# A change to a kernel

A Trainium2 kernel in Tile for eight cores. Each change is traced through the code before it is run; then its result is given, and at the end why.

## The inputs

From the reference program:

~~~python
D_MODEL = 1024
BATCH = 1
SEQ = 256
DEPTH = 2
CHUNK = 64
N_EVEN = (DEPTH + 1) // 2
N_ODD = DEPTH // 2
CONV_DIM = D_MODEL // 2
SHORT_CONV_K = 3
HGRN_WIDTH = D_MODEL // 2
HGRN_HEAD_DIM = 128
HGRN_HEADS = HGRN_WIDTH // HGRN_HEAD_DIM
IN_SPLITS = [CONV_DIM, 2 * CONV_DIM, 3 * CONV_DIM,
             3 * CONV_DIM + HGRN_WIDTH, 3 * CONV_DIM + 2 * HGRN_WIDTH,
             3 * CONV_DIM + 3 * HGRN_WIDTH]
IN_PROJ_DIM = 3 * CONV_DIM + 4 * HGRN_WIDTH
CONF_K = 31
D_FF = 2816
N_EXPERTS = 8
TOP_K = 2
D_FF_EXPERT = 3584
EPS = 1e-6
kernel_name = "hybrid_shortconv_hgrn2_conformer_moe"
_drawn_inputs = setup_float32
def setup_float32(seed: int = 0) -> dict:
    key = jax.random.key(0)
    ks = jax.random.split(key, 32)
    D = D_MODEL
    nrm = lambda k, shape, fan_in: jax.random.normal(k, shape, jnp.float32) * (fan_in ** -0.5)
    gain = lambda k, shape: 1.0 + 0.02 * jax.random.normal(k, shape, jnp.float32)
    small = lambda k, shape: 0.01 * jax.random.normal(k, shape, jnp.float32)
    return {
        'x': jax.random.normal(ks[0], (BATCH, SEQ, D), jnp.float32),
        'ev_norm_mix': gain(ks[1], (N_EVEN, D)),
        'ev_w_in': nrm(ks[2], (N_EVEN, D, IN_PROJ_DIM), D),
        'ev_conv_w': nrm(ks[3], (N_EVEN, SHORT_CONV_K, CONV_DIM), SHORT_CONV_K),
        'hgrn_lower_bounds': 0.1 * jax.random.normal(ks[4], (DEPTH + 1, HGRN_WIDTH), jnp.float32),
        'ev_gnorm': gain(ks[5], (N_EVEN, HGRN_HEAD_DIM)),
        'ev_w_out': nrm(ks[6], (N_EVEN, D, D), D),
        'ev_norm_ffn': gain(ks[7], (N_EVEN, D)),
        'ev_ffn_w1': nrm(ks[8], (N_EVEN, D, D_FF), D),
        'ev_ffn_w3': nrm(ks[9], (N_EVEN, D, D_FF), D),
        'ev_ffn_w2': nrm(ks[10], (N_EVEN, D_FF, D), D_FF),
        'od_norm_mix': gain(ks[11], (N_ODD, D)),
        'od_w_pw1': nrm(ks[12], (N_ODD, D, 2 * D), D),
        'od_b_pw1': small(ks[13], (N_ODD, 2 * D)),
        'od_w_dw': nrm(ks[14], (N_ODD, CONF_K, D), CONF_K),
        'od_b_dw': small(ks[15], (N_ODD, D)),
        'od_ln_g': gain(ks[16], (N_ODD, D)),
        'od_ln_b': small(ks[17], (N_ODD, D)),
        'od_w_pw2': nrm(ks[18], (N_ODD, D, D), D),
        'od_b_pw2': small(ks[19], (N_ODD, D)),
        'od_norm_ffn': gain(ks[20], (N_ODD, D)),
        'od_router': nrm(ks[21], (N_ODD, D, N_EXPERTS), D),
        'od_moe_w1': nrm(ks[22], (N_ODD, N_EXPERTS, D, D_FF_EXPERT), D),
        'od_moe_w3': nrm(ks[23], (N_ODD, N_EXPERTS, D, D_FF_EXPERT), D),
        'od_moe_w2': nrm(ks[24], (N_ODD, N_EXPERTS, D_FF_EXPERT, D), D_FF_EXPERT),
        'final_norm': gain(ks[25], (D,)),
    }
def setup_float32(seed=0):
    import zlib
    import numpy as np
    out = dict(_drawn_inputs(seed))
    spreads = {}
    factors = {'ev_norm_ffn': 2.796,
     'od_b_pw1': 26.824,
     'od_b_dw': 3.247,
     'od_ln_b': 38.491,
     'od_b_pw2': 5.549,
     'od_norm_ffn': 2.941,
     'final_norm': 22.2,
     'od_ln_g': 2.863,
     'ev_gnorm': 2.939}
    for name, (base, spread) in spreads.items():
        noise = np.random.default_rng([zlib.crc32(name.encode()), seed]).standard_normal(out[name].shape)
        drawn = base * np.exp(spread * noise) if base else spread * noise
        out[name] = __import__('jax').numpy.asarray(drawn.astype(out[name].dtype))
    for name, factor in factors.items():
        out[name] = (out[name] * factor).astype(out[name].dtype)
    return out
def setup_inputs():
    return {k: jnp.asarray(v).astype(jnp.bfloat16) for k, v in setup_float32(0).items()}
~~~

## The kernel

This version passes the check below.

~~~python
from concourse import mybir
import concourse.bass as bass
S8 = ("core_a", "core_b", "hbm")
F32 = mybir.dt.float32
F16 = mybir.dt.float16
BF16 = mybir.dt.bfloat16
I32 = mybir.dt.int32
AF = mybir.ActivationFunctionType
OP = mybir.AluOpType
EPS = 1e-6
def input_shard_spec():
    return {
        "ev_w_out": (None, None, S8),
        "ev_ffn_w1": (None, None, S8),
        "ev_ffn_w3": (None, None, S8),
        "ev_ffn_w2": (None, S8, None),
        "od_moe_w1": (None, S8, None, None),
        "od_moe_w3": (None, S8, None, None),
        "od_moe_w2": (None, S8, None, None),
    }
def kernel(tc, ins, outs):
    nc = tc.nc
    G = [list(range(8))]
    V, A, P, T, SP = nc.vector, nc.scalar, nc.gpsimd, nc.tensor, nc.sync
    pid = nc.partition_id()
    head = pid // 2
    G0, G1, G2, G3, G4 = 1, 1, 1, 8, 9
    def mm(out, lhsT, rhs, start, stop, **kw):
        return T.matmul(out, lhsT=lhsT, rhs=rhs, start=start, stop=stop, **kw)
    with (
        tc.sbuf_pool(name="sb", bufs=1) as sb,
        tc.psum_pool(name="ps", bufs=8) as pp,
    ):
        class Region:
            def __init__(self, base, size):
                self.base, self.size, self.cur = base, size, 0
            def at(self, off, size):
                return Region(self.base + off, size)
            def __call__(self, shape, dt, name):
                n = 1
                for d in shape[1:]:
                    n *= d
                n = (n * mybir.dt.size(dt) + 31) // 32 * 32
                assert self.cur + n <= self.size, (name, self.cur, n, self.size)
                t = sb.tile(list(shape), dt, name=name, offset=self.base + self.cur)
                self.cur += n
                return t
        HT = 3584
        rA = Region(0, 32 * HT)
        rB = Region(32 * HT, 57344)
        rH = Region(172032, 16384)
        rK = Region(188416, 212800 - 188416)
        rS1 = rA.at(16 * HT, 16 * HT)
        rF, rC = rA.at(28 * HT, 2 * HT), rA.at(30 * HT, 2 * HT)
        rX = rH.at(0, 16384)
        q0, q1, q2, q3 = (rB.at(14336 * i, 14336) for i in range(4))
        home = {}
        for reg, names in (
            (q0, "w13 wo xo"), (q1, "w2f pw1 Yg"), (q2, "dg Pf uT"), (q3, "H1 sqh Pr up cv Cg"),
            (rF, "zz0 zz1 st ss pr"), (rC, "Rh Rht zc sc_ tc_"),
            (rK, "wr wrb yT h1s h1o h2s H2 nbg iota ltri"),
            (rH, "pw2"), (rX, "xt onesf maskf"),
        ):
            for n in names.split():
                home[n] = reg
        cur = [rS1]
        def AL(shape, dt, name):
            return home.get(name, cur[0])(shape, dt, name)
        def bank(name, dt=F32):
            return pp.tile([128, 512 if dt == F32 else 1024], dt, tag="b", name=name)
        xt = AL([128, 2, 1024], BF16, "xt")
        for t in range(2):
            SP.dma_start(out=xt[:, t, :], in_=ins["x"][0, 128 * t:128 * t + 128, :])
        Vg = rX([128, 128], BF16, "Vg")
        V.memset(Vg[:], 0.0)
        A.dma_start(out=Vg[0:8, :], in_=ins["ev_norm_mix"][0].rearrange("(k p) -> k p", p=128))
        A.preload_act_table_set("natural_log_exp_and_others")
        identf = rK([128, 128], F32, "identf")
        P.memset(identf[:], 1.0)
        P.affine_select(out=identf[:], in_=identf[:], pattern=[[1, 128]], compare_op=OP.is_equal, fill=0.0, base=0, channel_multiplier=-1)
        identb = rK([128, 128], BF16, "identb")
        V.tensor_copy(identb[:], identf[:])
        ident16 = rK([128, 128], F16, "ident16")
        V.tensor_copy(ident16[:], identf[:])
        ones = rK([128, 128], BF16, "ones")
        V.memset(ones[:], 1.0)
        onesm = rK([128, 128], BF16, "onesm")
        V.memset(onesm[:], 1.0 / 1024)
        onesf = AL([128, 256], F32, "onesf")
        V.memset(onesf[:], 1.0)
        epst = rK([128, 1], F32, "epst")
        V.memset(epst[:], EPS)
        maskf = AL([128, 384], F32, "maskf")
        P.memset(maskf[:], 1.0)
        for c0, n, in ((0, 256), (256, 128)):
            P.affine_select(out=maskf[:, c0:c0 + n], in_=maskf[:, c0:c0 + n], pattern=[[1, n]], compare_op=OP.is_ge, fill=0.0, base=0, channel_multiplier=-1)
        warmb = bank("warmb")
        def warm(n, after):
            with tc.issue_after(after.ins):
                for _ in range(n):
                    mm(warmb[:].rearrange("p (a b) -> p a b", a=4), ones[:], ones[:].unsqueeze(1).broadcast_to([128, 4, 128]), True, True)
        def rstd(out, ss, n, tmp):
            A.activation(tmp, ss, AF.Ln, bias=epst[0:tmp.shape[0], :], scale=1.0 / n)
            return A.activation(out, tmp, AF.Exp, scale=-0.5)
        def sigm(out, z, tmp, scale=1.0, negbias=0.0):
            A.activation(tmp, z, AF.Exp, scale=-scale, bias=negbias)
            A.activation(tmp, tmp, AF.Ln, bias=1.0)
            A.activation(out, tmp, AF.Exp, scale=-1.0)
        for _ in range(6):
            mm(warmb[:].rearrange("p (a b) -> p a b", a=4), ones[:], ones[:].unsqueeze(1).broadcast_to([128, 4, 128]), True, True)
        Vr = rX([128, 128], BF16, "Vr")
        V.memset(Vr[:], 0.0)
        A.dma_start(out=Vr[98:101, :], in_=ins["hgrn_lower_bounds"][:, bass.ds(head * 128, 128)])
        A.dma_start(out=Vr[101:102, 64:128], in_=ins["ev_gnorm"][:, bass.ds((pid % 2) * 64, 64)])
        A.dma_start(out=Vr[102:105, 0:64], in_=ins["ev_conv_w"][0, :, bass.ds(pid * 64, 64)])
        Vq = rX([128, 128], BF16, "Vq")
        V.memset(Vq[:], 0.0)
        for i, n in enumerate(["ev_norm_ffn", "od_norm_mix", "od_ln_g", "od_ln_b", "od_b_pw2", "od_norm_ffn"]):
            P.dma_start(out=Vq[8 * i + 8:8 * i + 16, :], in_=ins[n][0].rearrange("(k p) -> k p", p=128))
        P.dma_start(out=Vq[56:64, :], in_=ins["final_norm"][:].rearrange("(k p) -> k p", p=128))
        P.dma_start(out=Vq[64:95, :], in_=ins["od_w_dw"][0, :, bass.ds(pid * 128, 128)])
        P.dma_start(out=Vq[95:96, :], in_=ins["od_b_dw"][:, bass.ds(pid * 128, 128)])
        P.dma_start(out=Vq[96:97, :], in_=ins["od_b_pw1"][:, bass.ds(pid * 128, 128)])
        P.dma_start(out=Vq[97:98, :], in_=ins["od_b_pw1"][:, bass.ds(pid * 128 + 1024, 128)])
        win = ins["ev_w_in"][0]
        def wload(t, off, n):
            SP.dma_start(out=t, in_=win[:, bass.ds(off, n)].rearrange("(k p) n -> p k n", p=128))
        wf = AL([128, 8, 128], BF16, "wf")
        wload(wf[:], head * 128 + 2048, 128)
        wq = AL([128, 8, 128], BF16, "wq")
        wload(wq[:], head * 128 + 1536, 128)
        wi = AL([128, 8, 128], BF16, "wi")
        wload(wi[:, :, 0:64], pid * 64 + 2624 - (pid % 2) * 128, 64)
        wload(wi[:, :, 64:128], pid * 64 + 2560, 64)
        wac = AL([128, 8, 128], BF16, "wac")
        wload(wac[:, :, 0:64], pid * 64, 64)
        wload(wac[:, :, 64:128], pid * 64 + 1024, 64)
        wbg = AL([128, 8, 128], BF16, "wbg")
        wload(wbg[:, :, 0:64], pid * 64 + 512, 64)
        wload(wbg[:, :, 64:128], pid * 64 + 3072, 64)
        bulk = []
        gates = []
        def bload(out, in_):
            d = SP.dma_start(out=out, in_=in_)
            sync = mybir.DependencyInfo(mybir.DependencyClass.Sync, mybir.DependencyReason.DATA)
            if bulk:
                tc.add_manual_dep(d.ins, bulk[-1].ins.name, mybir.DependencyInfo(mybir.DependencyClass.NoSync, mybir.DependencyReason.DATA), reason="bulk order")
            if len(bulk) >= 3:
                tc.add_manual_dep(d.ins, bulk[-3].ins.name, sync, reason="bulk window")
            while gates:
                tc.add_manual_dep(d.ins, gates.pop().ins.name, sync, reason="bulk gate")
            bulk.append(d)
        wo = AL([128, 8, 128], BF16, "wo")
        for h in range(2):
            bload(wo[64 * h:64 * h + 64], ins["ev_w_out"][0, 512 * h:512 * h + 512, :].rearrange("(r p) n -> p r n", p=64))
        w13 = AL([128, 8, 2, 352], BF16, "w13")
        for j, n in enumerate(["ev_ffn_w1", "ev_ffn_w3"]):
            bload(w13[:, :, j, :], ins[n][0].rearrange("(k p) n -> p k n", p=128))
        w2f = AL([128, 3, 1024], BF16, "w2f")
        bload(w2f[:, 0:2, :], ins["ev_ffn_w2"][0, 0:256, :].rearrange("(k p) n -> p k n", p=128))
        bload(w2f[0:96, 2, :], ins["ev_ffn_w2"][0, 256:352, :])
        W13 = {}
        W2 = [None] * 28
        w2t = {}
        def wpiece(q, w, kp):
            t = rA.at((8 * q + 4 * w + kp) * HT, HT)([128, 2, 896], BF16, f"wm{q}{w}{kp}")
            src = ins["od_moe_w3" if w else "od_moe_w1"][0, 0]
            bload(t[:], src[256 * kp:256 * kp + 256, 896 * q:896 * q + 896].rearrange("(k p) n -> p k n", p=128))
            for k in range(2):
                W13[q, w, 2 * kp + k] = t[:, k, :]
        def w2piece(q, a):
            if a == 0:
                w2t[q] = rB.at(14336 * q, 14336)([128, 7, 1024], BF16, f"wm2{q}")
            n = 1 if a > 3 and q == 3 else min(2, 7 - a)
            f = 7 * q + a
            bload(w2t[q][:, a:a + n, :], ins["od_moe_w2"][0, 0][128 * f:128 * f + 128 * n, :].rearrange("(k p) n -> p k n", p=128))
            for c in range(n):
                W2[f + c] = w2t[q][:, a + c, :]
        todo = []
        for kind, q in (("13", 0), ("13", 1), ("2", 0), ("13", 2), ("2", 1), ("13", 3), ("2", 2), ("2", 3)):
            if kind == "13":
                todo += [(wpiece, (q, w, kp)) for w in range(2) for kp in range(4)]
            else:
                todo += [(w2piece, (q, a)) for a in ((0, 2, 4, 5, 6) if q == 3 else (0, 2, 4, 6))]
        def wpieces(n):
            for _ in range(n):
                fn, args = todo.pop(0)
                fn(*args)
        wpieces(1)
        xg = AL([128, 8, 256], F16, "xg")
        pv = bank("pv", BF16)
        T.transpose(pv[:, 0:128], Vg[:], identb[:])
        gm = rK([128, 8], F32, "gm")
        x_ = V.tensor_copy(gm[:], pv[:, 0:8])
        dgx = [AL([128, 128], F32, f"dgx{t}") for t in range(2)]
        junk = AL([128, 1024], BF16, "junk")
        sx = rK([128, 2], F32, "sx")
        for t in range(2):
            A.activation(junk[:], xt[:, t, :], AF.Square, accum_out=sx[:, t:t + 1])
        rx = rK([128, 2], F32, "rx")
        rstd(rx[:], sx[:], 1024, sx[:])
        for kb in range(2):
            pt = bank("pt", BF16)
            for kk in range(4):
                for t in range(2):
                    T.transpose(pt[:, kk * 256 + t * 128:kk * 256 + t * 128 + 128], xt[:, t, (kb * 4 + kk) * 128:(kb * 4 + kk) * 128 + 128], identb[:])
            for kk in range(4):
                k = kb * 4 + kk
                if k == 6:
                    for t in range(2):
                        with tc.issue_after(x_.ins):
                            x_ = V.tensor_scalar_mul(dgx[t][:], identf[:], rx[:, t:t + 1])
                with tc.issue_after(x_.ins):
                    x_ = V.tensor_scalar_mul(xg[:, k, :], pt[:, kk * 256:kk * 256 + 256], gm[:, k:k + 1])
        pv = bank("pv", BF16)
        T.transpose(pv[:, 0:128], Vr[:], identb[:])
        VS = rK([128, 128], F32, "VS")
        xo = AL([128, 2, 128], BF16, "xo")
        def proj(w, name):
            p = bank(name)
            for k in range(8):
                mm(p[:, 0:256], w[:, k, :], xg[:, k, :], k == 0, k == 7)
            return p
        pR = bank("pR")
        pf = bank("pf")
        for k in range(4):
            mm(pf[:, 0:256], wf[:, k, :], xg[:, k, :], k == 0, False)
        for t in range(2):
            mm(pR[:, 128 * t:128 * t + 128], onesf[:, 0:128], dgx[t][:], True, True)
        for k in range(4, 8):
            mm(pf[:, 0:256], wf[:, k, :], xg[:, k, :], False, k == 7)
        Rb_ = AL([128, 256], F32, "Rb_")
        A.activation(Rb_[:], pR[:, 0:256], AF.Copy)
        Rb = Rb_[:]
        psc = bank("psc")
        with tc.issue_after(x_.ins):
            v_ = V.tensor_copy(VS[:], pv[:, 0:128])
        R2 = AL([128, 256], F32, "R2")
        P.tensor_tensor(out=R2[0:64, :], in0=Rb[0:64, :], in1=Rb[0:64, :], op=OP.mult)
        lbm = rK([128, 1], F32, "lbm")
        V.tensor_tensor(out=lbm[:], in0=VS[:, 98:99], in1=VS[:, 99:100], op=OP.max)
        V.tensor_tensor(out=lbm[:], in0=lbm[:], in1=VS[:, 100:101], op=OP.max)
        lbe = rK([128, 3], F32, "lbe")
        lbe_ = V.tensor_scalar(out=lbe[:], in0=VS[:, 98:101], scalar1=lbm[:], scalar2=None, op0=OP.subtract)
        lbs = rK([128, 1], F32, "lbs")
        A.activation(lbe[:], lbe[:], AF.Exp, accum_out=lbs[:])
        V.reciprocal(lbs[:], lbs[:])
        lb = rK([128, 1], F32, "lb")
        V.tensor_tensor(out=lb[:], in0=lbe[:, 0:1], in1=lbs[:], op=OP.mult)
        oml = rK([128, 1], F32, "oml")
        V.tensor_scalar(out=oml[:], in0=lb[:], scalar1=-1.0, scalar2=1.0, op0=OP.mult, op1=OP.add)
        noml = rK([128, 1], F32, "noml")
        noml_ = V.tensor_scalar(out=noml[:], in0=lb[:], scalar1=1.0, scalar2=None, op0=OP.subtract)
        pq = proj(wq, "pq")
        pvv = bank("pvv")
        for t in range(2):
            for k in range(8):
                mm(pvv[:, t * 128:t * 128 + 128], xg[:, k, t * 128:t * 128 + 128], wi[:, k, :], k == 0, k == 7)
        iota = AL([128, 256], F16, "iota")
        P.iota(iota[:], pattern=[[1, 256]], base=0, channel_multiplier=0, allow_small_or_imprecise_dtypes=True)
        onec = rK([128, 1], F32, "onec")
        P.memset(onec[:], 1.0)
        ltri = AL([128, 128], F32, "ltri")
        P.memset(ltri[:], 1.0)
        P.affine_select(out=ltri[:], in_=ltri[:], pattern=[[1, 128]], compare_op=OP.is_gt, fill=0.0, base=0, channel_multiplier=-1)
        pac = proj(wac, "pac")
        pbg = proj(wbg, "pbg")
        def et(name, shape=(128, 256), dt=F32):
            return AL(shape, dt, name)
        zf = et("zf")
        with tc.issue_after(lbe_.ins):
            zf_ = V.tensor_tensor(out=zf[:], in0=pf[:, 0:256], in1=Rb, op=OP.mult)
        with tc.issue_after(zf_.ins), tc.issue_after(noml_.ins):
            V.memset(psc[64:128, 0:384], 0.0)
            V.tensor_copy(xo[:], xt[:, :, bass.ds(pid * 128, 128)])
        tf = et("tf")
        sg = et("sg")
        sigm(sg[:], zf[:], tf[:])
        lf = et("lf")
        A.activation(lf[:], sg[:], AF.Ln, scale=oml[:], bias=lb[:])
        bb = et("bb")
        V.tensor_tensor_scan(bb[:], onesf[:], lf[:], 0.0, op0=OP.mult, op1=OP.add)
        kk_ = et("kk_")
        V.tensor_scalar(out=kk_[:], in0=sg[:], scalar1=noml[:], scalar2=oml[:], op0=OP.mult, op1=OP.add)
        bb4 = bb[:].rearrange("p (c l) -> p c l", l=64)
        nanc = et("nanc", (128, 4))
        V.tensor_scalar_mul(nanc[:].unsqueeze(2), bb4[:, :, 31:32], -1.0)
        D1 = et("D1", (128, 4, 64))
        V.tensor_tensor(out=D1[:], in0=bb4, in1=bb4[:, :, 31:32].broadcast_to([128, 4, 64]), op=OP.subtract)
        E2 = et("E2")
        A.activation(E2[:], D1[:].rearrange("p c l -> p (c l)"), AF.Exp, scale=-1.0)
        qn = et("qn")
        V.tensor_tensor(out=qn[:], in0=pq[:, 0:256], in1=Rb, op=OP.mult)
        kt = et("kt")
        V.tensor_tensor(out=kt[:], in0=kk_[:], in1=E2[:], op=OP.mult)
        Eq = et("Eq", (128, 4, 256))
        qs = et("qs", (128, 4, 256))
        for c in range(4):
            eq_ = A.activation(Eq[:, c, 64 * c:], bb[:, 64 * c:], AF.Exp, bias=nanc[:, c:c + 1])
            q_ = V.tensor_tensor(out=qs[:, c, 64 * c:], in0=qn[:, 64 * c:], in1=Eq[:, c, 64 * c:], op=OP.mult)
        vs = et("vs", (128, 2, 128))
        with tc.issue_after(eq_.ins):
            for t in range(2):
                A.activation(vs[:, t, :], pvv[:, t * 128:t * 128 + 128], AF.Copy, scale=rx[:, t:t + 1])
        with tc.issue_after(q_.ins):
            zbg = et("zbg")
            z_ = V.tensor_tensor(out=zbg[:], in0=pbg[:, 0:256], in1=Rb, op=OP.mult)
        for c in range(4):
            t, h = c // 2, c % 2
            n = 256 - 64 * c
            c1 = 256 * (t + 1) - 128 * t
            mm(psc[64 * h:64 * h + 64, c1 - n:c1], kt[:, 64 * c:64 * c + 64], qs[:, c, 64 * c:], True, True)
        sm = et("sm", (128, 384))
        with tc.issue_after(z_.ins):
            sm_ = V.tensor_tensor(out=sm[:], in0=psc[:, 0:384], in1=maskf[:], op=OP.mult)
        yT = et("yT", dt=F16)
        with tc.issue_after(sm_.ins):
            sgg = et("sgg")
            gt_ = et("gt_")
            sigm(sgg[64:128, :], zbg[64:128, :], gt_[64:128, :])
            ax2 = et("ax2")
            V.tensor_tensor(out=ax2[0:64, :], in0=pac[0:64, 0:256], in1=R2[0:64, :], op=OP.mult)
            cx = et("cx", (128, 258))
            V.memset(cx[0:64, 0:2], 0.0)
            V.tensor_tensor(out=cx[0:64, 2:258], in0=ax2[0:64, :], in1=pac[64:128, 0:256], op=OP.mult)
            cva = et("cva")
            cvb = et("cvb")
            cv_ = A.activation(cva[0:64, :], cx[0:64, 2:258], AF.Copy, scale=VS[0:64, 104:105])
            V.scalar_tensor_tensor(out=cvb[0:64, :], in0=cx[0:64, 1:257], scalar=VS[0:64, 103:104], in1=cva[0:64, :], op0=OP.mult, op1=OP.add)
            V.scalar_tensor_tensor(out=cva[0:64, :], in0=cx[0:64, 0:256], scalar=VS[0:64, 102:103], in1=cvb[0:64, :], op0=OP.mult, op1=OP.add)
            wg = et("wg")
            V.scalar_tensor_tensor(out=wg[64:128, :], in0=zbg[64:128, :], scalar=VS[64:128, 101:102], in1=sgg[64:128, :], op0=OP.mult, op1=OP.mult)
            V.tensor_tensor(out=yT[0:64, :], in0=cva[0:64, :], in1=zbg[0:64, :], op=OP.mult)
        po = bank("po")
        mm(po[:, 0:256], vs[:, 0, :], sm[:, 0:256], True, False, skip_group_check=True)
        mm(po[:, 128:256], vs[:, 1, :], sm[:, 256:384], False, True, skip_group_check=True)
        osq = et("osq", dt=BF16)
        with tc.issue_after(cv_.ins):
            A.activation(osq[:], po[:, 0:256], AF.Square)
        pso = bank("pso")
        last_po = T.matmul(pso[:, 0:256], lhsT=ones[:], rhs=osq[:], start=True, stop=True)
        pv2 = bank("pv2", BF16)
        T.transpose(pv2[:, 0:128], Vq[:], identb[:])
        VT = rK([128, 128], F32, "VT")
        Ro = et("Ro")
        Rot = et("Rot")
        ro_ = rstd(Ro[:], pso[:, 0:256], 128, Rot[:])
        with tc.issue_after(ro_.ins):
            A.activation(VT[:], pv2[:, 0:128], AF.Copy)
        orn = et("orn")
        V.tensor_tensor(out=orn[64:128, :], in0=po[64:128, 0:256], in1=wg[64:128, :], op=OP.mult)
        last_y = V.tensor_tensor(out=yT[64:128, :], in0=orn[64:128, :], in1=Ro[64:128, :], op=OP.mult)
        def allgather(dst, src, pat="R p f -> S p R f", sizes=None):
            with tc.collective(replica_groups=G, shared_outs=[dst], sems=1) as cc:
                inc = cc.remote_dma_broadcast_einops(dst, src, remote_sem=cc.sems[0], repeat=pat, sizes=sizes)
                cc.wait_inc(cc.sems[0], inc, acquire=[dst])
        def alltoall(dst, src):
            with tc.collective(replica_groups=G, shared_outs=[dst], sems=1) as cc:
                inc = cc.remote_dma_broadcast_einops(dst, src, remote_sem=cc.sems[0], rearrange="R p S c -> S p R c")
                cc.wait_inc(cc.sems[0], inc, acquire=[dst])
        def halves(dst, src, **pat):
            with tc.collective(replica_groups=G, shared_outs=dst, sems=2) as cc:
                inc = [cc.remote_dma_broadcast_einops(dst[h], src[h], remote_sem=cc.sems[h], **pat) for h in range(2)]
                for h in range(2):
                    cc.wait_inc(cc.sems[h], inc[h], acquire=[dst[h]])
        GATHER = dict(repeat="R p f -> S p R f")
        SCATTER = dict(rearrange="R p S c -> S p R c")
        cur[0] = None
        Yg = AL([128, 2, 8, 128], F16, "Yg")
        halves([Yg[:, 0], Yg[:, 1]], [yT[:, 0:128], yT[:, 128:256]], **GATHER)
        with tc.issue_after(last_y.ins), tc.issue_after(ro_.ins):
            for k in range(8):
                wv = w13[:, k].rearrange("p j n -> p (j n)")
                if k < 5:
                    V.tensor_scalar_mul(wv.bitcast(F16), wv, VT[:, 8 + k:9 + k])
                else:
                    A.activation(wv.bitcast(F16), wv, AF.Copy, scale=VT[:, 8 + k:9 + k])
        warm(8, last_po)
        gates.append(last_y)
        wpieces(G0)
        h1s = et("h1s", dt=F16)
        h1o = et("h1o")
        for h in range(2):
            ph = bank("ph")
            mm(ph[:, 0:128], xo[:, h, :], identb[:], True, False)
            for r in range(8):
                i_ = mm(ph[:, 0:128], wo[:, r, :], Yg[:, h, r, :], False, r == 7)
            c_ = V.tensor_copy(h1s[:, 128 * h:128 * h + 128], ph[:, 0:128])
            A.activation(h1o[:, 128 * h:128 * h + 128], ph[:, 0:128], AF.Copy)
        warm(6, i_)
        gates.append(c_)
        dg = AL([128, 31, 128], BF16, "dg")
        def diag(j0, j1, after):
            with tc.issue_after(after.ins):
                V.tensor_tensor(out=dg[:, j0:j1, :], in0=identb[:].unsqueeze(1).broadcast_to([128, j1 - j0, 128]), in1=VT[:, 64 + j0:64 + j1].unsqueeze(2).broadcast_to([128, j1 - j0, 128]), op=OP.mult)
        pw1 = AL([128, 8, 2, 128], BF16, "pw1")
        for j in range(2):
            bload(pw1[:, :, j, :], ins["od_w_pw1"][0, :, bass.ds(pid * 128 + 1024 * j, 128)].rearrange("(k p) n -> p k n", p=128))
        wrb = AL([128, 8, 8], BF16, "wrb")
        bload(wrb[:], ins["od_router"][0].rearrange("(k p) n -> p k n", p=128))
        pw2 = AL([128, 8, 1024], BF16, "pw2")
        for h in range(4):
            bload(pw2[:, 2 * h:2 * h + 2, :], ins["od_w_pw2"][0, 256 * h:256 * h + 256, :].rearrange("(k p) n -> p k n", p=128))
        wpieces(G1)
        wr = AL([128, 8, 8], F32, "wr")
        nbg = AL([128, 1], F32, "nbg")
        with tc.issue_after(c_.ins):
            V.tensor_scalar_mul(nbg[:], VT[:, 97:98], -1.0)
        diag(7, 13, c_)
        sqh = AL([128, 2, 8, 128], BF16, "sqh")
        Rh, Rht = et("Rh"), et("Rht")
        def stats(H):
            p = bank("pst")
            for h in range(2):
                A.activation(sqh[:, h, 0:4, :], H[:, h, 0:4, :], AF.Square)
                V.tensor_tensor(out=sqh[:, h, 4:8, :], in0=H[:, h, 4:8, :], in1=H[:, h, 4:8, :], op=OP.mult)
                V.tensor_tensor(out=sqh[:, h, 0:4, :], in0=sqh[:, h, 0:4, :], in1=sqh[:, h, 4:8, :], op=OP.add)
                V.tensor_tensor(out=sqh[:, h, 0:2, :], in0=sqh[:, h, 0:2, :], in1=sqh[:, h, 2:4, :], op=OP.add)
                for k in range(2):
                    i_ = mm(p[:, 128 * h:128 * h + 128], ones[:], sqh[:, h, k, :], k == 0, k == 1)
            rstd(Rh[:], p[:, 0:256], 1024, Rht[:])
            return i_
        H1 = AL([128, 2, 8, 128], F16, "H1")
        halves([H1[:, 0], H1[:, 1]], [h1s[:, 0:128], h1s[:, 128:256]], **GATHER)
        uT = AL([128, 3, 256], F16, "uT")
        MT = [(0, 128), (128, 128), (256, 96)]
        zzs = [AL([128, 2, 256], F32, f"zz{i}") for i in range(2)]
        st, ss, pr = et("st"), et("ss"), et("pr")
        for mi, (m0, ms) in enumerate(MT):
            pz = bank("pz")
            for h, j in ((0, 0), (0, 1), (1, 0), (1, 1)) if mi == 0 else ((0, 0), (0, 1)):
                for k in range(8):
                    w_ = w13[:, k, j, m0:m0 + ms].bitcast(F16)
                    if mi == 0:
                        mm(pz[0:ms, j * 256 + h * 128:j * 256 + h * 128 + 128], w_, H1[:, h, k, :], k == 0, k == 7)
                    else:
                        mm(pz[0:ms, j * 256:j * 256 + 256].rearrange("p (h t) -> p h t", h=2), w_, H1[:, :, k, :], k == 0, k == 7)
            if mi == 0:
                stats(H1)
            zz = zzs[mi % 2]
            V.tensor_tensor(out=zz[0:ms], in0=pz[0:ms, :].rearrange("p (j t) -> p j t", j=2), in1=Rh[0:ms, :].unsqueeze(1).broadcast_to([ms, 2, 256]), op=OP.mult)
            sigm(ss[0:ms, :], zz[0:ms, 0, :], st[0:ms, :])
            V.tensor_tensor(out=pr[0:ms, :], in0=zz[0:ms, 0, :], in1=zz[0:ms, 1, :], op=OP.mult)
            V.tensor_tensor(out=uT[0:ms, mi, :], in0=pr[0:ms, :], in1=ss[0:ms, :], op=OP.mult)
        Pf = AL([128, 2, 8, 128], F16, "Pf")
        pp2 = [bank(f"pp2{j}") for j in range(4)]
        for mi, (m0, ms) in enumerate(MT):
            for c0, cn in ((0, 256),) if mi < 2 else ((0, 128), (128, 128)):
                for D in range(8):
                    o_ = (D % 2) * 256 + c0
                    i_ = mm(pp2[D // 2][:, o_:o_ + cn], w2f[0:ms, mi, D * 128:D * 128 + 128], uT[0:ms, mi, c0:c0 + cn], mi == 0 and D % 2 == 0, mi == 2, skip_group_check=True)
        warm(6, i_)
        for h in range(2):
            for j in range(4):
                o_ = Pf[:, h, 2 * j:2 * j + 2, :]
                i_ = pp2[j][:].rearrange("p (d h t) -> p d h t", d=2, h=2)[:, :, h, :]
                if j % 2 == 0:
                    c_ = V.tensor_copy(o_, i_)
                else:
                    a_ = A.activation(o_, i_, AF.Copy)
        gates.append(a_)
        wpieces(G2)
        diag(13, 23, c_)
        with tc.issue_after(a_.ins):
            for k in range(8):
                wv = pw1[:, k].rearrange("p j n -> p (j n)")
                A.activation(wv.bitcast(F16), wv, AF.Copy, scale=VT[:, 16 + k:17 + k])
        Pr = AL([128, 2, 8, 128], F16, "Pr")
        halves([Pr[:, 0], Pr[:, 1]], [Pf[:, 0], Pf[:, 1]], **SCATTER)
        h2s = et("h2s", dt=F16)
        for h in range(2):
            ph2 = bank("ph2")
            for r in range(8):
                i_ = mm(ph2[:, 0:128], ident16[:], Pr[:, h, r, :], r == 0, r == 7)
            c_ = V.tensor_tensor(out=h2s[:, 128 * h:128 * h + 128], in0=ph2[:, 0:128], in1=h1o[:, 128 * h:128 * h + 128], op=OP.add)
        warm(6, i_)
        gates.append(c_)
        wpieces(G3)
        diag(23, 31, c_)
        H2off = rK.cur
        H2 = AL([128, 2, 8, 128], F16, "H2")
        halves([H2[:, 0], H2[:, 1]], [h2s[:, 0:128], h2s[:, 128:256]], **GATHER)
        pz = bank("pzc")
        for h in range(2):
            for j in (1, 0):
                for k in range(8):
                    i_ = mm(pz[:, j * 256 + h * 128:j * 256 + h * 128 + 128], pw1[:, k, j, :].bitcast(F16), H2[:, h, k, :], k == 0, k == 7)
        stats(H2)
        warm(12, i_)
        zc = et("zc", (128, 2, 256))
        for j in (1, 0):
            V.tensor_tensor(out=zc[:, j, :], in0=pz[:, j * 256:j * 256 + 256], in1=Rh[:], op=OP.mult)
        sc_ = et("sc_")
        tc_ = et("tc_")
        sigm(sc_[:], zc[:, 1, :], tc_[:], negbias=nbg[:])
        up = et("up", (128, 286), F16)
        V.memset(up[:, 0:30], 0.0)
        V.scalar_tensor_tensor(out=up[:, 30:286], in0=zc[:, 0, :], scalar=VT[:, 96:97], in1=sc_[:], op0=OP.add, op1=OP.mult)
        pcv = bank("pcv")
        ND = 7
        for j in range(ND, 31):
            i_ = mm(pcv[:, 0:256], dg[:, j, :], up[:, j:j + 256], j == ND, j == 30)
        cacc = [Rh, Rht]
        V.tensor_scalar(out=cacc[0][:], in0=up[:, 0:256], scalar1=VT[:, 64:65], scalar2=VT[:, 95:96], op0=OP.mult, op1=OP.add)
        for j in range(1, ND):
            V.scalar_tensor_tensor(out=cacc[j % 2][:], in0=up[:, j:j + 256], scalar=VT[:, 64 + j:65 + j], in1=cacc[(j - 1) % 2][:], op0=OP.mult, op1=OP.add)
        warm(5, i_)
        cv = et("cv", dt=F16)
        c_ = V.tensor_tensor(out=cv[:], in0=pcv[:, 0:256], in1=cacc[(ND - 1) % 2][:], op=OP.add)
        Cg = AL([128, 8, 32], F16, "Cg")
        alltoall(Cg[:], cv[:].rearrange("p (s c) -> p s c", s=8))
        gates.append(c_)
        wpieces(G4)
        h2b = rK([128, 8, 32], F32, "h2b")
        V.tensor_tensor(out=h2b[:], in0=H2[:, bass.ds(pid // 4, 1), :, bass.ds((pid % 4) * 32, 32)].rearrange("p a k t -> p (a k) t"), in1=VT[:, 40:48].unsqueeze(2).broadcast_to([128, 8, 32]), op=OP.add)
        h3 = rK([128, 8, 32], F32, "h3")
        Xs = rK([32, 1032], BF16, "Xs")
        Xtoff = rK.cur
        Xt = rK([128, 2, 1032], BF16, "Xt")
        cur[0] = rK.at(rK.cur, rK.size - rK.cur)
        last_mm = [None]
        def colsum(src, name, w=ones):
            p = bank(name)
            for k in range(8):
                last_mm[0] = mm(p[:, 0:32], w[:], src[:, k, :], k == 0, k == 7)
            return p
        def b8(ap):
            return ap.unsqueeze(1).broadcast_to([128, 8, 32])
        def b32(ap):
            return ap.unsqueeze(2).broadcast_to([128, 8, 32])
        pmu = colsum(Cg, "pmu", onesm)
        Tmp0 = rK.cur + cur[0].cur
        xc = et("xc", (128, 8, 32))
        xc_ = V.tensor_tensor(out=xc[:], in0=Cg[:], in1=b8(pmu[:, 0:32]), op=OP.subtract)
        with tc.issue_after(xc_.ins):
            V.tensor_copy(wr[:], wrb[:])
        sqc = et("sqc", (128, 8, 32), BF16)
        A.activation(sqc[:], xc[:], AF.Square)
        pvr = colsum(sqc, "pvr")
        warm(7, last_mm[0])
        Rl = et("Rl", (128, 32))
        Rlt = et("Rlt", (128, 32))
        rstd(Rl[:], pvr[:, 0:32], 1024, Rlt[:])
        zn = et("zn", (128, 8, 32))
        V.tensor_tensor(out=zn[:], in0=xc[:], in1=b32(VT[:, 24:32]), op=OP.mult)
        V.tensor_tensor(out=zn[:], in0=zn[:], in1=b8(Rl[:]), op=OP.mult)
        V.tensor_tensor(out=zn[:], in0=zn[:], in1=b32(VT[:, 32:40]), op=OP.add)
        sl = et("sl", (128, 8, 32))
        sigm(sl[:], zn[:], xc[:])
        zl = et("zl", (128, 8, 32), F16)
        V.tensor_tensor(out=zl[:], in0=zn[:], in1=sl[:], op=OP.mult)
        pp3 = bank("pp3")
        for m in range(8):
            for r in range(8):
                i_ = mm(pp3[:, m * 32:m * 32 + 32], pw2[:, r, m * 128:m * 128 + 128], zl[:, r, :], r == 0, r == 7)
        warm(4, i_)
        V.tensor_tensor(out=h3[:].rearrange("p m t -> p (m t)"), in0=pp3[:, 0:256], in1=h2b[:].rearrange("p m t -> p (m t)"), op=OP.add)
        A.activation(sqc[:], h3[:], AF.Square)
        hg = xc
        V.tensor_tensor(out=hg[:], in0=h3[:], in1=b32(VT[:, 48:56]), op=OP.mult)
        def tokstat(sq, name):
            p = bank("p" + name)
            for k in range(8):
                mm(p[0:32, 0:1], sq[:, k, :], ones[:, 0:1], k == 0, k == 7)
            r, rt = et("r" + name, (32, 1)), et("rt" + name, (32, 1))
            rstd(r[:], p[0:32, 0:1], 1024, rt[:])
            return r
        r3 = tokstat(sqc, "r3")
        pl = bank("pl")
        for k in range(8):
            i_ = mm(pl[0:32, 0:8], hg[:, k, :], wr[:, k, :], k == 0, k == 7)
        hg16 = et("hg16", (128, 8, 32), F16)
        A.activation(hg16[:], hg[:], AF.Copy)
        pTx = [bank("pTx", F16) for _ in range(2)]
        with tc.issue_after(i_.ins):
            for m in range(8):
                t_ = T.transpose(pTx[m // 4][0:32, (m % 4) * 128:(m % 4) * 128 + 128], hg16[:, m, :], ident16[:])
        lg = et("lg", (32, 8))
        V.tensor_scalar_mul(lg[:], pl[0:32, 0:8], r3[:])
        m8 = et("m8", (32, 8))
        V.max(out=m8[:], in_=lg[:])
        le = et("le", (32, 8))
        l_ = V.tensor_scalar(out=le[:], in0=lg[:], scalar1=m8[:, 0:1], scalar2=None, op0=OP.subtract)
        with tc.issue_after(l_.ins):
            V.tensor_scalar_mul(Xs[:, 0:512], pTx[0][0:32, 0:512], r3[:])
        e_ = A.activation(le[:], le[:], AF.Exp)
        with tc.issue_after(e_.ins):
            a_ = A.activation(Xs[:, 512:1024], pTx[1][0:32, 0:512], AF.Copy, scale=r3[:])
        gs = et("gs", (32, 8))
        gsum = et("gsum", (32, 1))
        V.scalar_tensor_tensor(out=gs[:], in0=lg[:], scalar=m8[:, 1:2], in1=le[:], op0=OP.is_ge, op1=OP.mult, accum_out=gsum[:])
        V.reciprocal(gsum[:], gsum[:])
        g_ = V.tensor_scalar_mul(Xs[:, 1024:1032].bitcast(F16), gs[:], gsum[:])
        pzt = [bank(f"pzm{i}") for i in range(3)]
        acc = [bank(f"acc{j}") for j in range(4)]
        with tc.issue_after(g_.ins):
            for b in pzt + acc[:1]:
                V.memset(b[:], 0.0)
        with tc.issue_after(a_.ins):
            A.preload_act_table_set("silu_and_others")
            for b in acc[1:]:
                A.activation(b[:].rearrange("p (a b) -> p a b", a=4), ones[:].unsqueeze(1).broadcast_to([128, 4, 128]), AF.Copy, scale=0.0)
        warm(19, t_)
        gates.append(a_)
        wpieces(len(todo))
        allgather(Xt[:], Xs[:], "R (p t) c -> S (R p) t c", sizes={"p": 16, "t": 2})
        h3h = rH.at(14336, 2048)([128, 256], F16, "h3h")
        with tc.issue_after(g_.ins):
            V.tensor_copy(h3h[:], h3[:].rearrange("p m t -> p (m t)"))
        cur[0] = rK.at(Tmp0, 5632)
        gate = et("gate", (128, 2))
        V.tensor_copy(gate[:].unsqueeze(2), Xt[:, :, 1024:1032].bitcast(F16)[:, :, bass.ds(pid, 1)])
        sel = et("sel", (128, 2))
        s2 = et("s2", (128, 1))
        V.tensor_scalar(out=sel[:], in0=gate[:], scalar1=0.0, scalar2=0.0, op0=OP.is_gt, op1=OP.add, accum_out=s2[:])
        pn = pzt[2]
        mm(pn[:, 0:1], ltri[:], s2[:], True, True)
        mm(pn[0:1, 2:3], onec[:], s2[:], True, True)
        cnt = et("cnt", (1, 4), I32)
        big = et("big", (1, 3))
        d_ = V.tensor_scalar(out=cnt[:, 0:1], in0=pn[0:1, 2:3], scalar1=1.0, scalar2=None, op0=OP.max)
        reg = T.value_load(cnt[0:1, 0:1], min_val=1, max_val=256)
        msh = T.move_shape([T.shape_register(0)], [[(1, reg)]])
        def dyn(ap, i=0):
            return ap.shape_from_register(T.shape_register(i))
        pos = et("pos", (128, 2))
        V.tensor_copy(pos[:, 0:1], pn[:, 0:1])
        V.tensor_tensor(out=pos[:, 1:2], in0=pn[:, 0:1], in1=sel[:, 0:1], op=OP.add)
        Pm = AL([128, 2, 256], BF16, "Pm")
        Pg = AL([128, 2, 256], BF16, "Pg")
        for t in range(2):
            d_ = V.tensor_scalar(out=Pm[:, t, :], in0=iota[:], scalar1=pos[:, t:t + 1], scalar2=sel[:, t:t + 1], op0=OP.is_equal, op1=OP.mult)
        with tc.issue_after(d_.ins):
            for i, w in enumerate((512.0, 256.0, 128.0)):
                V.tensor_scalar(out=big[:, i:i + 1], in0=pn[0:1, 2:3], scalar1=128.5, scalar2=w, op0=OP.is_gt, op1=OP.mult)
            V.tensor_scalar(out=cnt[:, 1:4], in0=big[:], scalar1=1.0, scalar2=None, op0=OP.max)
        XeT = rK.at(H2off, 4096)([128, 8, 256], BF16, "XeT")
        with tc.issue_after(msh.ins):
            for j in range(4):
                for kk in range(2):
                    k = 2 * j + kk
                    for t in range(2):
                        mm(dyn(acc[j][:, kk * 256:kk * 256 + 256]), Xt[:, t, k * 128:k * 128 + 128], dyn(Pm[:, t, :]), t == 0, t == 1)
                o_ = XeT[:, 2 * j:2 * j + 2, :].rearrange("p k n -> p (k n)")
                if j % 2 == 0:
                    V.tensor_copy(o_, acc[j][:])
                else:
                    A.activation(o_, acc[j][:], AF.Copy)
        for t in range(2):
            V.tensor_scalar(out=Pg[:, t, :], in0=iota[:], scalar1=pos[:, t:t + 1], scalar2=gate[:, t:t + 1], op0=OP.is_equal, op1=OP.mult)
        rH2 = rH.at(0, 14336)
        hT = rH2([128, 28, 256], BF16, "hT")
        sl1 = [AL([128, 256], BF16, f"sl1{i}") for i in range(2)]
        PgT = AL([128, 2, 128, 2], BF16, "PgT")
        def gather_back():
            for j in range(2):
                pgt = acc[2 + j][:, 0:128].bitcast(BF16)
                for t in range(2):
                    T.transpose(pgt[:, t * 128:t * 128 + 128], Pg[:, t, j * 128:j * 128 + 128], identb[:])
                V.tensor_copy(PgT[:, j].rearrange("p q t -> p t q"), pgt[:, 0:256].rearrange("p (t q) -> p t q", t=2))
        with tc.issue_after(msh.ins):
            last_a, msh2, msh3 = [None], [], []
            def up_f(f):
                if f == 4:
                    gather_back()
                    for i in (1, 2, 3):
                        r_ = T.value_load(cnt[0:1, i:i + 1], min_val=1, max_val=512)
                        msh2.append(T.move_shape([T.shape_register(i)], [[(1, r_)]]))
                    for e in (V, A):
                        r_ = e.value_load(cnt[0:1, 1:2], min_val=1, max_val=512)
                        msh3.append(e.move_shape([e.shape_register(0)], [[(1, r_)]]))
                pz = pzt[f % 3]
                q, fo = f // 7, (f % 7) * 128
                for j in range(2):
                    for k in range(8):
                        mm(dyn(pz[:, j * 256:j * 256 + 256]), W13[q, j, k][:, fo:fo + 128], dyn(XeT[:, k, :]), k == 0, k == 7)
                last_a[0] = A.activation(sl1[f % 2][:], pz[:, 0:256], AF.Silu)
                v_ = V.tensor_tensor(out=hT[:, f, :], in0=sl1[f % 2][:], in1=pz[:, 256:512], op=OP.mult)
            def down_w(f):
                for m in range(8):
                    mm(dyn(acc[m // 2][:, (m % 2) * 256:(m % 2) * 256 + 256]), W2[f][:, m * 128:m * 128 + 128], dyn(hT[:, f, :]), f == 0 and m % 2 == 0, f == 20, skip_group_check=True)
            def down_t(f):
                ws = [W2[f][:, 512 * h:512 * h + 512] for h in range(2)]
                with tc.issue_after(msh2[2].ins):
                    for h in range(2):
                        mm(dyn(tsb[h][:], 1), hT[:, f, 128:256], dyn(ws[h], 1), f == 21, f == 27, skip_group_check=True)
                for h in range(2):
                    mm(tsa[h][:], hT[:, f, 0:128], ws[h], f == 21, f == 27, skip_group_check=True)
            for f in range(14):
                up_f(f)
            for f in range(7):
                down_w(f)
            for f in range(14, 21):
                up_f(f)
            for f in range(7, 14):
                down_w(f)
            for f in range(21, 28):
                up_f(f)
            for f in range(14, 21):
                down_w(f)
            yE = rK.at(H2off, 4096)([128, 8, 256], BF16, "yE")
            for j in range(4):
                o_ = yE[:, 2 * j:2 * j + 2, :].rearrange("p m n -> p (m n)")
                if j % 2 == 0:
                    V.tensor_copy(o_, acc[j][:])
                else:
                    A.activation(o_, acc[j][:], AF.Copy)
            tsa, tsb = pzt[0:2], [pzt[2], warmb]
            for f in range(21, 23):
                down_t(f)
            for m in range(8):
                h, c0 = m // 4, (m % 4) * 128
                with tc.issue_after(msh2[2].ins):
                    mm(dyn(tsb[h][:, c0:c0 + 128], 3), yE[:, m, 128:256], dyn(identb[:], 3), False, False, skip_group_check=True)
                mm(tsa[h][:, c0:c0 + 128], yE[:, m, 0:128], identb[:], False, False, skip_group_check=True)
            for f in range(23, 28):
                down_t(f)
        a_ = last_a[0]
        yt = rA.at(0, 2 * HT)([128, 2, 1024], BF16, "yt")
        Ys = [rA.at((2 + i) * HT, HT)([128, 8, 4, 32], BF16, f"Ys{i}") for i in range(2)]
        with tc.issue_after(a_.ins):
            A.preload_act_table_set("natural_log_exp_and_others")
        P.memset(yt[:, 1, :], 0.0)
        for i, e in enumerate((V, A)):
            o_, i_ = (t.shape_from_register(e.shape_register(0)) for t in (yt[:, 1, 512 * i:512 * i + 512], tsb[i][:]))
            with tc.issue_after(msh3[i].ins):
                if i == 0:
                    V.tensor_copy(o_, i_)
                else:
                    A.activation(o_, i_, AF.Copy)
        for i in range(2):
            V.tensor_copy(yt[:, 0, 256 * i:256 * i + 256], tsa[0][:, 256 * i:256 * i + 256])
            A.activation(yt[:, 0, 512 + 256 * i:768 + 256 * i], tsa[1][:, 256 * i:256 * i + 256], AF.Copy)
        PgTf = PgT[:].rearrange("p j q t -> p j (q t)")
        for jj in range(4):
            pys = bank("pys")
            for j in range(2):
                for mm_ in range(2):
                    m = 2 * jj + mm_
                    o_, r_ = pys[:, mm_ * 256:mm_ * 256 + 256], PgTf[:, j]
                    if j:
                        with tc.issue_after(msh2[2].ins):
                            i_ = mm(dyn(o_, 2), yt[:, j, m * 128:m * 128 + 128], dyn(r_, 2), False, True, skip_group_check=True)
                    else:
                        mm(o_, yt[:, j, m * 128:m * 128 + 128], r_, mm_ == 0, False, skip_group_check=True)
            p_ = pys[:].rearrange("p (m s t) -> p s m t", m=2, s=8)
            o_ = Ys[jj // 2][:, :, 2 * (jj % 2):2 * (jj % 2) + 2, :]
            if jj % 2 == 0:
                V.tensor_copy(o_, p_)
            else:
                A.activation(o_, p_, AF.Copy)
        warm(6, i_)
        Yr = [rA.at((4 + i) * HT, HT)([128, 8, 128], BF16, f"Yr{i}") for i in range(2)]
        with tc.collective(replica_groups=G, shared_outs=[Yr[0][:], Yr[1][:]], sems=2) as cc:
            inc = [cc.remote_dma_broadcast_einops(Yr[i][:], Ys[i][:].rearrange("p s m t -> p s (m t)"), remote_sem=cc.sems[i], rearrange="R p S c -> S p R c") for i in range(2)]
            for i in range(2):
                cc.wait_inc(cc.sems[i], inc[i], acquire=[Yr[i][:]])
        cur[0] = rA.at(6 * HT, 4 * HT)
        pfin = [bank(f"pfin{i}") for i in range(2)]
        sqf = et("sqf", (128, 8, 32), BF16)
        hf16 = et("hf16", (128, 8, 32), F16)
        for i in range(2):
            mm(pfin[i][:, 0:128], ident16[:], h3h[:, 128 * i:128 * i + 128], True, False)
            for r in range(8):
                mm(pfin[i][:, 0:128], identb[:], Yr[i][:, r, :], False, r == 7)
            hf = pfin[i][:, 0:128].rearrange("p (m t) -> p m t", m=4)
            A.activation(sqf[:, 4 * i:4 * i + 4], hf, AF.Square)
            V.tensor_tensor(out=hf16[:, 4 * i:4 * i + 4], in0=hf, in1=VT[:, 56 + 4 * i:60 + 4 * i].unsqueeze(2).broadcast_to([128, 4, 32]), op=OP.mult)
        pT = [bank("pT", F16) for _ in range(2)]
        rf = tokstat(sqf, "rf")
        for m in range(8):
            T.transpose(pT[m // 4][0:32, (m % 4) * 128:(m % 4) * 128 + 128], hf16[:, m, :], ident16[:])
        ot = AL([32, 4, 256], BF16, "ot")
        for i in range(2):
            V.tensor_scalar_mul(ot[:, 2 * i, :], pT[i][0:32, 0:256], rf[:])
            A.activation(ot[:, 2 * i + 1, :], pT[i][0:32, 256:512], AF.Copy, scale=rf[:])
        og = rA.at(10 * HT, 6 * HT)([32, 4, 8, 256], BF16, "og")
        with tc.collective(replica_groups=G, shared_outs=[og[:, j] for j in range(4)], sems=4) as cc:
            inc = [cc.remote_dma_broadcast_einops(og[:, j], ot[:, j, :], remote_sem=cc.sems[j], repeat="R p f -> S p R f") for j in range(4)]
            for j in range(4):
                cc.wait_inc(cc.sems[j], inc[j], acquire=[og[:, j]])
        for j in range(4):
            SP.dma_start(out=outs[0][0].rearrange("(r p) n -> p r n", p=32)[:, :, 256 * j:256 * j + 256], in_=og[:, j])
~~~

## The check

Each version is built for the chip and then run in the instruction-level simulator with its race detector on. The run must end, and the outputs must be finite and agree with the reference within bounds. A version can fail by a data race, a semaphore race, a deadlock, NaN or inf, wrong values, a read of memory that it has not written, or a refusal by the build. The simulator fills memory that was never written with NaN and refuses most reads of bytes that still belong to an earlier tile. Tile gives a tile its slot at its first write; tiles of one tag take their slots in the order in which the code first writes them, while other ready work may be reordered; a deadlock over slots is found when the kernel is built.

## Change 1, to the kernel above

~~~diff
--- before.py
+++ after.py
@@ -151,8 +151,9 @@
                 tc.add_manual_dep(d.ins, gates.pop().ins.name, sync, reason="bulk gate")
             bulk.append(d)
         wo = AL([128, 8, 128], BF16, "wo")
-        for h in range(2):
-            bload(wo[64 * h:64 * h + 64], ins["ev_w_out"][0, 512 * h:512 * h + 512, :].rearrange("(r p) n -> p r n", p=64))
+        bload(wo[:], ins["ev_w_out"][0].rearrange("(p r) n -> p r n", p=128))
+        wr8 = q3.at(8192, 2048)([8, 1024], BF16, "wr8")
+        bload(wr8[:], ins["od_router"][0].rearrange("(k p) n -> k (p n)", p=128))
         w13 = AL([128, 8, 2, 352], BF16, "w13")
         for j, n in enumerate(["ev_ffn_w1", "ev_ffn_w3"]):
             bload(w13[:, :, j, :], ins[n][0].rearrange("(k p) n -> p k n", p=128))
@@ -367,7 +368,13 @@
         SCATTER = dict(rearrange="R p S c -> S p R c")
         cur[0] = None
         Yg = AL([128, 2, 8, 128], F16, "Yg")
-        halves([Yg[:, 0], Yg[:, 1]], [yT[:, 0:128], yT[:, 128:256]], **GATHER)
+        with tc.collective(replica_groups=G, shared_outs=[Yg[:, 0], Yg[:, 1]], sems=2) as cc:
+            inc = [0, 0]
+            for h in range(2):
+                for g in range(2):
+                    inc[h] += cc.remote_dma_broadcast_einops(Yg[64 * g:64 * g + 64, h], yT[64 * g:64 * g + 64, 128 * h:128 * h + 128], remote_sem=cc.sems[h], repeat="R (a b) t -> S (R a) b t", sizes=dict(a=8, b=8))
+            for h in range(2):
+                cc.wait_inc(cc.sems[h], inc[h], acquire=[Yg[:, h]])
         with tc.issue_after(last_y.ins), tc.issue_after(ro_.ins):
             for k in range(8):
                 wv = w13[:, k].rearrange("p j n -> p (j n)")
@@ -375,7 +382,12 @@
                     V.tensor_scalar_mul(wv.bitcast(F16), wv, VT[:, 8 + k:9 + k])
                 else:
                     A.activation(wv.bitcast(F16), wv, AF.Copy, scale=VT[:, 8 + k:9 + k])
-        warm(8, last_po)
+        pwr = bank("pwr", BF16)
+        with tc.issue_after(last_po.ins):
+            for n in range(8):
+                i_ = T.transpose(pwr[:, 8 * n:8 * n + 8], wr8[:].rearrange("k (p n) -> k n p", n=8)[:, n, :], identb[0:8, 0:8])
+        wr = AL([128, 8, 8], F32, "wr")
+        warm(8, i_)
         gates.append(last_y)
         wpieces(G0)
         h1s = et("h1s", dt=F16)
@@ -396,16 +408,14 @@
         pw1 = AL([128, 8, 2, 128], BF16, "pw1")
         for j in range(2):
             bload(pw1[:, :, j, :], ins["od_w_pw1"][0, :, bass.ds(pid * 128 + 1024 * j, 128)].rearrange("(k p) n -> p k n", p=128))
-        wrb = AL([128, 8, 8], BF16, "wrb")
-        bload(wrb[:], ins["od_router"][0].rearrange("(k p) n -> p k n", p=128))
         pw2 = AL([128, 8, 1024], BF16, "pw2")
         for h in range(4):
             bload(pw2[:, 2 * h:2 * h + 2, :], ins["od_w_pw2"][0, 256 * h:256 * h + 256, :].rearrange("(k p) n -> p k n", p=128))
         wpieces(G1)
-        wr = AL([128, 8, 8], F32, "wr")
         nbg = AL([128, 1], F32, "nbg")
         with tc.issue_after(c_.ins):
             V.tensor_scalar_mul(nbg[:], VT[:, 97:98], -1.0)
+            V.tensor_copy(wr[:].rearrange("p k n -> p n k"), pwr[:, 0:64].rearrange("p (n k) -> p n k", n=8))
         diag(7, 13, c_)
         sqh = AL([128, 2, 8, 128], BF16, "sqh")
         Rh, Rht = et("Rh"), et("Rht")
@@ -532,8 +542,6 @@
         Tmp0 = rK.cur + cur[0].cur
         xc = et("xc", (128, 8, 32))
         xc_ = V.tensor_tensor(out=xc[:], in0=Cg[:], in1=b8(pmu[:, 0:32]), op=OP.subtract)
-        with tc.issue_after(xc_.ins):
-            V.tensor_copy(wr[:], wrb[:])
         sqc = et("sqc", (128, 8, 32), BF16)
         A.activation(sqc[:], xc[:], AF.Square)
         pvr = colsum(sqc, "pvr")
~~~

### Trace

1. Hunks in order.
 - `wo` becomes one load, `"(p r) n -> p r n"`. A new tile `wr8` [8,1024] BF16 sits at q3+8192 and is filled by a second bulk load.
 - The Yg gather changes from `halves` to four remote broadcasts on two semaphores, with pattern `"R (a b) t -> S (R a) b t"`.
 - A new PSUM tile `pwr` (tag "b") takes eight transposes of `wr8`. `wr` is allocated earlier in rK, and `warm(8, ...)` now follows the last transpose.
 - `wrb`, its load and the late allocation of `wr` go. A `V.tensor_copy` into `wr` is added after `c_`.
 - The late `V.tensor_copy(wr[:], wrb[:])` goes.

2. Does the new `wo` row order match the new Yg order? Before, partition 64h+p at index r held row 512h+64r+p. Now `wo[P, r]` holds row 8P+r. For group g, core R, local row i=8a+b, the old meaning gives feature 512g+64R+8a+b, which equals 8(64g+8R+a)+b. The destination is `Yg[64*g:64*g+64, h]`, at partition 64g+(R a)=64g+8R+a and index b, so the feature is 8P+b.
 - First: g=0, R=0, i=0 gives P=0, b=0, row 0.
 - Middle: g=0, R=3, i=13 gives feature 205; P=24+1=25, b=5, and 8·25+5=205.
 - Last: g=1, R=7, i=63 gives feature 1023; P=64+56+7=127, b=7.
 The contraction `mm(ph, wo[:, r, :], Yg[:, h, r, :], ...)` pairs equal features and covers all 1024.

3. Is every byte of Yg written? Per h and g the destination is [64,8,128]. R·a=64 partitions, b=8 and t=128 fill it; g=0,1 gives 128 partitions and h=0,1 both halves. The source slice [64,128] factors as (8·8) by 128, and `sizes=dict(a=8, b=8)` fixes the split.

4. The source view splits the partition axis, with b stepping single partitions. The Trainium skill warns in its DMA page that an SBUF-side pattern whose non-leading dimension steps whole partitions mis-addresses. Does that apply to the lowered DMA? The source rows (a b) are 64 consecutive partitions, so they can be walked as one leading dimension, or one DMA per a or b. Which form the helper emits is not printed. The printed `allgather(Xt[:], Xs[:], "R (p t) c -> S (R p) t c", sizes={"p": 16, "t": 2})` asks for the same kind of split: a source partition index divided into destination partition and free index. Its result feeds the expert gating, where a wrong address would spoil the output of the checked version. The helper therefore handles this split; what remains is only its freedom over b=8 and 64-partition slices.

5. Can the wait on `cc.sems[h]` pass early? Two broadcasts per h increment it, and `inc[h] +=` sums both returned amounts before `cc.wait_inc(cc.sems[h], inc[h], ...)`. The wait needs the whole sum, so no subset of arrivals meets it. h=0 and h=1 use separate semaphores. The pieces for g=0 and g=1 go to disjoint partitions, so they need no order between themselves. `acquire=[Yg[:, h]]` names the same bytes as the two entries of `shared_outs`, and later matmuls read them behind it. Both pieces read `yT`, whose writers are the two `V.tensor_tensor` lines on rows 0:64 and 64:128; Tile orders them.

6. Is q3+8192 free for `wr8`? sqh is 2·8·128·2=4096 bytes, at 0..4096; H1 takes 4096..8192; Pr takes 8192..12288. `wr8` covers 8192..10240, so it overlaps Pr alone among the early tiles (and `wm2` 3 much later). Its only readers are the eight transposes before the first Yg matmul. Pr receives remote data only after the FFN, on every core. Could a fast core send into Pr while a slow core still reads `wr8`? Pr's senders need Pf, which needs all of H1, which needs h1s of every core. On TensorE a core's h1s matmuls stand in code after its transposes, and the tile release of `wr8` orders the local claim of Pr. The overlap is closed by that dependency chain as well as by the tracker.

7. Is the load of `wr8` right? `od_router[0]` is [1024,8]; `"(k p) n -> k (p n)"` with p=128 gives 8 rows of 1024 contiguous elements, filling the tile. So `wr8[k, 8p+n]` is router row 128k+p, column n. The bulk window takes one `wo` load fewer and one `wr8` load more, with no gate pending there.

8. Transposes: the input view `[:, n, :]` is [8,128] with element step 8; the identity is `identb[0:8, 0:8]`; the output `pwr[:, 8n:8n+8]` is [128,8] BF16. K=8, M=128, and eight moving columns agree; both operands start at partition 0. The skill's PSUM page says a 2-byte transpose writes two slots per 4-byte word and is exact for aligned even unit-step runs. Offsets 0, 16, ..., 112 bytes and length 8 meet that. Such a transpose clears the bank's bits but not its data, so column 0..7 survives the next seven.

9. The copy `wr[:].rearrange("p k n -> p n k")` from `(n k)`: `wr[p,k,n]=pwr[p,8n+k]`, which is router row 128k+p, column n. Example k=5, p=3, n=2: pwr column 21, written by transpose n=2 at k=5, from `wr8[5, 26]`. It equals what `wrb` held, cast to FP32. VectorE takes a single BF16 PSUM input and writes SBUF, which is legal.

10. Could `pwr` starve tag "b"? `warmb` stays live. Around `pwr`, po, pso and pv2 may also be held, then two `ph`: six of eight. Earlier banks are drained by work leading to po. `pwr` is freed by a copy after `c_`, which needs only `ph`; nothing needed by `c_` waits for a bank that `pwr` holds. No cycle appears.

11. rK: `wrb` gave 8·8·2=128 bytes, now gone, so later rK offsets drop or reorder. `H2off`, `Tmp0` and `rK.cur` are computed from the cursor and follow. `wr` keeps 256 bytes of its own until the router matmul, with its single writer now earlier. The removed copy held no wait used by others: `xc_` is only used by that block. No name `wrb` is read any more.

12. Weighing: row order, router layout, PSUM writes and bank lifetimes all close. The riskiest new access is the partition-splitting broadcast into Yg, closed for values by 8(64g+8R+a)+b and for ordering by `inc[h] +=` with `cc.wait_inc`. A residual doubt is the unprinted helper's handling of sub-slices of a shared output. The forecast is a pass.

Verdict before the run: it passes the check (chance of passing: 83 in 100).

### Result

The version passed the check.

## Why change 1 passed

A near version deadlocked:

~~~text
concourse.bass_interp.DeadlockException: Deadlock detected!
Tile gt__360 (needed by I-361, InstActivation from kernel.py::106) is waiting for a slot of tag 'offset=99872 bytes=1024 bufs=1 align_bytes=32' of pool 'sb' (bufs=1); live tiles on the bytes of that tag's free slots: wr8_173.
Tile ax2_364 (needed by I-365, InstTensorTensor from kernel.py::323) is waiting for a slot of tag 'offset=100896 bytes=1024 bufs=1 align_bytes=32' of pool 'sb' (bufs=1); live tiles on the bytes of that tag's free slots: wr8_173.
[cut]
~~~

From that version to this one:

~~~diff
--- before.py
+++ after.py
@@ -152,6 +152,6 @@
             bulk.append(d)
         wo = AL([128, 8, 128], BF16, "wo")
-        bload(wo[:].rearrange("p b n -> p (b n)").rearrange("(r h a) c -> r h a c", h=2, a=8), ins["ev_w_out"][0].rearrange("(h r a b) n -> r h a (b n)", h=2, r=8, a=8))
-        wr8 = rF.at(0, 2048)([8, 1024], BF16, "wr8")
+        bload(wo[:], ins["ev_w_out"][0].rearrange("(p r) n -> p r n", p=128))
+        wr8 = q3.at(8192, 2048)([8, 1024], BF16, "wr8")
         bload(wr8[:], ins["od_router"][0].rearrange("(k p) n -> k (p n)", p=128))
         w13 = AL([128, 8, 2, 352], BF16, "w13")
@@ -369,5 +369,11 @@
         cur[0] = None
         Yg = AL([128, 2, 8, 128], F16, "Yg")
-        halves([Yg[:, 0], Yg[:, 1]], [yT[:, 0:128], yT[:, 128:256]], repeat="R (q b) t -> S (R q) b t", sizes=dict(q=16, b=8))
+        with tc.collective(replica_groups=G, shared_outs=[Yg[:, 0], Yg[:, 1]], sems=2) as cc:
+            inc = [0, 0]
+            for h in range(2):
+                for g in range(2):
+                    inc[h] += cc.remote_dma_broadcast_einops(Yg[64 * g:64 * g + 64, h], yT[64 * g:64 * g + 64, 128 * h:128 * h + 128], remote_sem=cc.sems[h], repeat="R (a b) t -> S (R a) b t", sizes=dict(a=8, b=8))
+            for h in range(2):
+                cc.wait_inc(cc.sems[h], inc[h], acquire=[Yg[:, h]])
         with tc.issue_after(last_y.ins), tc.issue_after(ro_.ins):
             for k in range(8):
~~~

The riskiest choice is where `wr8` lives. It is filled early by `bload(wr8[:], ...)` and freed only after its eight transposes, which stand under `tc.issue_after(last_po.ins)`. `last_po` reads `osq`; `osq` stands under `tc.issue_after(cv_.ins)`; `cv_` reads `cx`, and `cx` is computed from `ax2`. So nothing that the code first writes after `wr8` on the way to `last_po` may need the bytes of `wr8`.

The near version broke this. `rF.at(0, 2048)` starts at 28·3584 = 100352 and covers 100352..102400. The message puts `gt_` at 99872..100896 and `ax2` at 100896..101920, and names `wr8_173` as the live tile on both. `ax2` waits for the transposes, and they wait for `ax2`: a cycle found by the build.

The line that holds is `q3.at(8192, 2048)`, bytes 165888..167936. The scratch region `rS1` ends at 114688. In `q3`, H1 and sqh fill the first 8192 bytes, so the first later tenant is `Pr` at 8192..12288, which depends on the gathered `Yg` and not the reverse.

The changed gather also holds: feature 512g+64R+8a+b equals 8(64g+8R+a)+b, matching `wo`, and `inc[h] +=` announces the sum of both broadcasts for the readers of `Yg`.

The trace in hindsight. The forecast was right. Step 6 decided it: `wr8` shares early bytes with `Pr` alone. It tests that overlap for a race and never follows the transposes back through `last_po` and `cv_` to `ax2`, so the slot cycle is closed only implicitly. Its "dependency chain" is also overstated: no `h1s` matmul reads what the transposes write, so the ordering rests on the release of `wr8`, which the slot of `Pr` must wait for.

Step 10 is false in its count: "six of eight". warmb, po, pso, pv2, pwr and two ph make seven; that still fits. Its sentence that earlier banks are drained by work leading to `po` is also wrong for `pac`: `ax2` and `cx` read it, and they lead to `last_po` through `cv_`, not to `po`.

Step 4 rests on the helper's unprinted lowering, and step 6 partly on how an unprinted handshake holds peers off `Pr`. The pass settles both doubts for the simulator; on a chip, not run.

To carry over. When a preloaded tile is placed by hand in reused bytes and its readers are tied behind a later instruction, list every tile that the code first writes after it on the way to that instruction and check that none overlaps it. Tile's message in the near version shows that such an overlap, with a tile that the code first writes after the preloaded one, is a slot cycle.
